# A change to a kernel

A Trainium2 kernel in raw Bass. Each change is traced through the code before it is run; then its result is given, and at the end why.

## The inputs

From the reference program:

~~~python
D_MODEL = 1024
BATCH = 1
SEQ = 512
DEPTH = 1
D_FF = 2816
D_PLE = 256
D_GMLP = D_MODEL
N_SGU_GROUPS = 4
CHUNK = 128
D_POOL = D_MODEL
POOL_WINDOWS = (2, 4, 8, 16)
N_POOL_GROUPS = len(POOL_WINDOWS)
D_IN = 2 * D_GMLP + D_POOL + 2 * D_MODEL
EPS = 1e-6
PLE_DIM = 256
D_MIX = D_MODEL
HEAD_DIM = 64
RMS_EPS = 1e-6
CONV_W = D_MIX // 4
CONV_K = 3
NSA_HEADS = 6
NSA_KV_HEADS = 2
NSA_GROUP = NSA_HEADS // NSA_KV_HEADS
NSA_W = NSA_HEADS * HEAD_DIM
NSA_KV_W = NSA_KV_HEADS * HEAD_DIM
CMP_BLOCK = 32
CMP_STRIDE = 16
SLC_BLOCK = 64
SLC_TOPK = 16
WIN = 512
Q_BLOCK = 128
FORCE_SCORE = 1e4
DIL_PAIRS = ((128, 1), (512, 4), (2048, 16))
DIL_HEADS_PER_PAIR = 2
DIL_HEADS = DIL_HEADS_PER_PAIR * len(DIL_PAIRS)
DIL_W = DIL_HEADS * HEAD_DIM
DIL_BLOCK = 128
IN_SIZES = ((CONV_W,) * 4
            + (NSA_W,) + (NSA_KV_W,) * 6
            + (NSA_HEADS * 3, NSA_W)
            + (DIL_W,) * 4)
D_IN_2 = sum(IN_SIZES)
_drawn_inputs = setup_inputs
def setup_inputs(seed=0):
    out = dict(first_inputs(seed))
    for name, value in second_inputs(seed + 1).items():
        if name != "x":
            out[name + "_2"] = value
    return out
def setup_inputs(seed=0):
    import zlib
    import numpy as np
    out = dict(_drawn_inputs(seed))
    spreads = {}
    factors = {'ffn1_pre_g': 4.346,
     'ffn1_post_g': 6.114,
     'mix_pre_g': 3.965,
     'sgu_norm_g': 23.774,
     'sgu_b': 8.0,
     'pool_scale': 6.094,
     'mix_post_g': 4.649,
     'ffn2_pre_g': 7.28,
     'ffn2_post_g': 8.0,
     'ple_pre_g': 8.0,
     'ple_post_g': 5.193,
     'norm_mix_2': 3.697,
     'conv_b_2': 34.098,
     'cmp_pe_2': 3.257,
     'p_2': 4.297,
     'w_ple_gate_2': 6.116,
     'w_ple_proj_2': 4.275}
    for name, (base, spread) in spreads.items():
        noise = np.random.default_rng([zlib.crc32(name.encode()), seed]).standard_normal(out[name].shape)
        drawn = base * np.exp(spread * noise) if base else spread * noise
        out[name] = __import__('jax').numpy.asarray(drawn.astype(out[name].dtype))
    for name, factor in factors.items():
        out[name] = (out[name] * factor).astype(out[name].dtype)
    return out
~~~

## The kernel

This version passes the check below. Parts that the changes do not touch are left out, as marked.

~~~python
from contextlib import ExitStack
import concourse.bass as bass
from concourse import mybir
F32 = mybir.dt.float32
F32R = mybir.dt.float32r
BF16 = mybir.dt.bfloat16
ALU = mybir.AluOpType
ACT = mybir.ActivationFunctionType
AX = mybir.AxisListType.X
T = 512
D = 1024
KD = D // 128
# ... lines 13 to 23 left out
    def event(self, key, by=1):
        self.n += by
        self.at[key] = self.n
        return self.sem, by
class Idle:
    def then_inc(self, sem, by):
        return self
# ... lines 31 to 33 left out
    def wait_ge(self, signal, key):
        if self.e and self.met.get(signal, 0) < signal.at[key]:
            self.met[signal] = signal.at[key]
            self.e.wait_ge(signal.sem, signal.at[key])
# ... lines 38 to 45 left out
    def tensor_tensor(self, *a):
        return self.e.tensor_tensor(*a) if self.e else Idle()
# ... lines 48 to 77 left out
def two_blocks(nc, A, out):
    ctx = ExitStack()
    with ctx:
# ... lines 81 to 141 left out
        mixr = at("mixr", [128, 4, 256], F32, ah_o + 43008)
# ... lines 143 to 189 left out
        tmps = [tmp_t[:, i, :] for i in range(4)]
# ... lines 191 to 210 left out
        w_lo, x_lo, h_done, f_scaled = signal("w_lo"), signal("x_lo"), signal("h_done"), signal("f_scaled")
        r_done, diag_dve, rpre_done, mixed = signal("r_done"), signal("diag_dve"), signal("rpre_done"), signal("mixed")
# ... lines 213 to 215 left out
        const, gated_done, summed, pool_done = signal("const"), signal("gated_done"), signal("summed"), signal("pool_done")
# ... lines 217 to 234 left out
        PARTS = ((0, 3), (3, 6), (6, 9), (9, 11))
# ... lines 236 to 246 left out
        def ffn_units(name, wg, wu, wd):
            for q, (g0, g1) in enumerate(PARTS):
# ... lines 249 to 413 left out
        def prob(n, j):
            if n < DIL:
                s = 2 * (n % 4) + j
                return (prb[:, s, :] if s < 4 else tmps[s - 4])[:, 0:blocks(n) * 128]
# ... lines 418 to 424 left out
        x0_after = {"s1": "s0", "s2": "s1", "s3": "s2", "s4": "s3"}
# ... lines 426 to 448 left out
        def tensor(pe):
# ... lines 450 to 453 left out
            def gemm(group, x, tiles, by_token=False, order=None, pumps=(), hooks=None, ks=None, head=False, tail=False, banks=G, by_k=False):
# ... lines 455 to 461 left out
                if by_k:
                    del chunks[0:2]
                    for u in range(4):
                        n, kk = first + u // 2, u % 2
                        hi, lo, key = x[u]
                        for wi, xv in ((0, hi), (1, hi), (0, lo)):
                            pe.wait_ge(w_lo if wi else w_hi, n if kk else (n, "half"))
                            ready(x_lo if xv is lo else x_hi, key, None)
# ... lines 470 to 476 left out
                for chunk in chunks:
                    halves_ = (0, 1) if len(chunk) == 2 and not by_token else (None,)
                    parts = [(m, half) for half in halves_ for m in order]
                    for pi, (m, half) in enumerate(parts):
                        for u in chunk:
# ... lines 482 to 484 left out
                            for kk in range(kn):
# ... lines 486 to 492 left out
                                for wi, xv in ((0, hi), (1, hi), (0, lo)):
                                    start = u + kk == 0 and wi == 0 and xv is hi and not half
                                    stop = u + kk == nk - 1 and xv is lo
                                    if xv is lo:
                                        ready(x_lo, key, of)
# ... lines 498 to 504 left out
                                    elif xv is lo and kk == kn - 1 and pi == len(parts) - 1:
# ... lines 506 to 540 left out
            def spread(st):
                pe.wait_ge(r_done, st)
                for i in range(4):
                    t = pe.transpose(X[0 if st == "s4" else 1][:, i * 128:(i + 1) * 128], rtok[:, i:i + 1].to_broadcast([128, 128]), ident[:, :])
                t.then_inc(*spread_done.event(st))
            def pre_hooks(st):
                def sums():
                    pe.wait_ge(const, "ones")
                    pe.wait_ge(h_summed if st == "s4" else summed, (st, 0))
# ... lines 550 to 557 left out
                if st == "s2":
                    return {(6, 0): sums, (6, 1): factor}
                if st == "s4":
                    return {(2, 1): sums, (4, 1): factor}
                return {(6, 1): sums, (6, 2): factor} if st != "s3" else {(6, 1): sums}
# ... lines 563 to 585 left out
            def ffn(name, x, post, hooks, pumps=(), head=False):
                for q, (g0, g1) in enumerate(PARTS):
# ... lines 588 to 597 left out
            def fast(name, q):
# ... lines 599 to 601 left out
                for step, (product, pairs) in enumerate(STEPS):
                    n = first + step
                    pe.wait_ge(w_lo, n)
                    for j, p in enumerate(pairs):
                        key = ((name, q), p, LEFT_OF[product])
                        pe.wait_ge(x_hi, key)
                        pe.wait_ge(x_lo, key)
                        w = down_parts(n, j)
                        for t in range(2):
                            if p == 0 and product in onto:
                                pe.wait_ge(*freed(name, q, onto[product], t))
                            elif p == 0 and product == "P2":
                                if q:
                                    pe.wait_ge(*freed(name, q - 1, "P2", t))
                            elif p == 0:
# ... lines 617 to 625 left out
                            elif t and p == pairs[-1]:
# ... lines 627 to 645 left out
            for c in range(2):
                gemm(("v", c), XT["x1"], 4, by_token=True, head=c == 0,
                     hooks=head_hooks("p1", True, pre_hooks("s1")) if c == 0 else None)
                g_free[:] = [[(activated, ("v", i, c))] for i in range(4)]
            def sgu(j):
# ... lines 651 to 654 left out
                else:
                    pe.wait_ge(rpre_done, "s1")
# ... lines 657 to 672 left out
            def pooled(gi):
                pe.wait_ge(w_lo, ("poolw", gi))
                for n in range(2):
                    for kk in range(2):
                        j = 2 * gi + kk
                        pe.wait_ge(x_lo, ("diff", j))
# ... lines 679 to 720 left out
            ffn("ffn2", XT["x2"], "p3", head_hooks("p2", False, pre_hooks("s2")), (3,), head=True)
            drain(background)
            gemm(("pg", 0), XT["x3"], 4, by_token=True, head=True, hooks=head_hooks("p3", True, pre_hooks("s3")))
            g_free[:] = [[(activated, ("pg", 0, i))] for i in range(4)]
            gemm(("pg", 1), XT["x3"], 4, by_token=True)
            for i in range(4):
                for c in range(2):
# ... lines 728 to 734 left out
                    for k in range(2):
# ... lines 736 to 740 left out
                        pe.wait_ge(x_lo, key)
# ... lines 742 to 748 left out
            gemm(("dq",), XT["x4"], 3, banks=X[1:], hooks=pre_hooks("s4"))
# ... lines 750 to 752 left out
            def score(n, i, k0, q, k):
                nk = (i + 1) * 128 - k0
                o = 0 if n < DIL else place(n).start
                for c0 in range(0, nk, 256):
                    c1 = min(c0 + 256, nk)
                    for j in range(2):
                        if c0 == 0 and n == 0:
                            pe.wait_ge(rooted, "s4")
                            pe.wait_ge(rpre_done, "s4")
                        elif c0 == 0 and n > DIL and o == 0:
                            pe.wait_ge(nm_done, (TURNS[turn_no[n] - 1][-1], j))
                        elif c0 == 0 and n == DIL:
                            pe.wait_ge(mixed, ("cmp", j))
                        elif c0 == 0 and n < DIL:
# ... lines 767 to 783 left out
            def dilated():
# ... lines 785 to 789 left out
                def weigh(n):
                    i, gi = pairs_dil[n]
                    bank = G[3] if i % 2 else X[3]
                    if gi == 0:
                        if i == 0:
                            pe.wait_ge(scaled, ("p", 1))
                        elif i == 1:
# ... lines 797 to 984 left out
            def to_token(i, c):
                if c:
                    pe.wait_ge(*kept(i, 0))
                elif i < 2:
                    pe.wait_ge(exp_done, (PAIRS - 1, 1))
                elif i == 2:
# ... lines 991 to 1036 left out
        def scalar(act):
# ... lines 1038 to 1081 left out
            def cross(st, pre, gain, head, factor):
# ... lines 1083 to 1092 left out
                                   ACT.Square).then_inc(*squared.event((key, b, half)))
                if st == "p4":
                    split_hi()
                factor(0)
                norm_f(st, 0)
                if st != "p4":
                    split_hi()
                factor(1)
                norm_f(st, 1)
                factor(2)
                take(0, 0)
                take(1, 0)
                take(2, 0)
                norm_f(st, 2)
                take(3, 0)
                factor(3)
                norm_f(st, 3)
                take(4, 0)
                take(5, 0)
                square_h(0, 0)
                take(0, 1)
                take(1, 1)
                square_h(1, 0)
                take(2, 1)
                take(3, 1)
                split_hi()
                take(4, 1)
                take(5, 1)
                take(6, 0)
                take(7, 0)
                square_h(2, 0)
                square_h(3, 0)
                take(6, 1)
                take(7, 1)
                split_hi()
                for b in range(4):
                    square_h(b, 1)
                ahead(first + 2)
                if pre != "s4":
                    root(pre, "acc")
            def start_hi(k):
                act.wait_ge(h_done, ("x0", k))
                act.wait_ge(scaled, "g")
                act.activation(xh[:, k, :], hs[k], ACT.Copy, scale=col("ffn1_pre_g", k)).then_inc(*x_hi.event(("x0", k)))
            def root(st, key):
                act.wait_ge(sum_done, (st, key))
                act.activation(rtok[:, :], X[0][:, 0:4], ACT.Sqrt, bias=eps[:, 0:1], scale=1.0 / D).then_inc(*rooted.event(st))
            def sqrt_soon():
                act.wait_ge(const, "eps")
                act.activation(lnr[:, 0:1], eps[:, 0:1], ACT.Sqrt)
            def ffn(name, post, pre, gain, head, hooks, pumps=(), first=0):
                def left(q, g, piece):
                    pair, s = g - PARTS[q][0], 2 * (g % 2)
                    if piece == "a":
                        act.wait_ge(gated_done, (name, g, 0))
                        to, src = mixh[:, pair, 0, :], tmps[s][:, 0:256]
                    elif piece == "b":
                        act.wait_ge(gated_done, (name, g, 1))
                        to, src = mixh[:, pair, 1:3, :].rearrange("p a t -> p (a t)"), tmps[s + 1]
                    else:
                        act.wait_ge(mixed, (name, g, "S4"))
                        to, src = (v.rearrange("p a t -> p (a t)") for v in (mixh[:, pair, 3:7, :], mixr[:, :, :]))
                    act.activation(to, src, ACT.Copy).then_inc(*x_hi.event(((name, q), pair, piece)))
                def gather(q, product, bank):
                    half, c, sign = ADDS_TO[product]
                    for t in range(2):
                        act.wait_ge(acc_done, ((name, "fast", q, product), t))
                        act.activation(ft(t + 2 * half, c), bank[t][:, :], ACT.Copy,
                                       scale=float(sign)).then_inc(*taken.event((name, q, product, t)))
                for q, (g0, g1) in enumerate(PARTS):
                    for g in range(g0, g1):
                        if g or not first:
                            along((name, "gu", g), 4, ahead, background, pumps if g else (), hooks if g == 0 else None)
                        if q < 3 and g == g1 - 1:
                            ahead(plan[name, "fast", q][0])
                        for p in range(2):
                            s = acts[2 * (g % 2) + p]
                            act.wait_ge(scaled, (name, g, p))
                            act.activation(s, s, ACT.Silu).then_inc(*activated.event((name, g, p)))
                        if q < 3:
                            left(q, g, "a")
                            left(q, g, "b")
                            if g == g1 - 1:
                                ahead(plan[name, "fast", q][0] + 1)
                            left(q, g, "s")
                            continue
                        for p in range(2):
                            act.wait_ge(gated_done, (name, g, p))
                            operand(HT[name], 2 * (g - g0) + p, tmps[2 * (g % 2) + p])
                    if q < 3:
                        for step in range(len(STEPS)):
                            ahead(plan[name, "fast", q][0] + step)
                            if q == 0:
                                for after, product, bank in ((4, "P1", G[0:2]), (6, "P5", G[2:4]), (8, "P6", G[0:2])):
                                    if step == after:
                                        gather(q, product, bank)
                        if q == 0:
                            gather(q, "P4", G[0:2])
                        continue
                    for c in range(2):
                        along((name, "dn", c), 4, ahead, leave=c)
                        if c:
                            sqrt_soon()
                            break
                        for i in range(4):
                            act.wait_ge(f_scaled, (name, 1, c, i))
                            square_f(post, c, i)
                def factor(i):
                    act.wait_ge(f_scaled, (name, 1, 1, i))
                    square_f(post, 1, i)
                    root_f(post, i)
                cross(post, pre, gain, head, factor)
            def split_half(n, kk):
                act.wait_ge(raw_in[n], n)
                act.activation(whi[:, n, kk * 512:(kk + 1) * 512], raw[:, n, kk * 512:(kk + 1) * 512],
                               ACT.Copy).then_inc(*w_hi.event(n if kk else (n, "half")))
            act.wait_ge(turned, 0)
            act.wait_ge(scaled, "g")
            act.activation(xh[:, 0, :], X[0][:, :], ACT.Copy, scale=col("ffn1_pre_g", 0)).then_inc(*x_hi.event(("x0", 0)))
            split_half(0, 0)
            start_hi(1)
# ... lines 1214 to 1243 left out
            ffn("ffn1", "p1", "s1", "mix_pre_g", ("v", 0), hooks)
            for c in range(2):
                if c:
                    along(("v", c), 4, ahead)
                for i in range(4):
                    act.wait_ge(acc_done, (("v", c), i))
                    act.wait_ge(r_done, "s1")
# ... lines 1251 to 1256 left out
            def sgu(j):
                act.wait_ge(gated_done, ("sgu", j))
                operand(AT["a"], j, tmps[j % 4])
# ... lines 1260 to 1285 left out
            def pooled(gi):
                for n in range(2):
                    di = 2 * gi + n
                    s = tmps[2 * (gi % 2) + n]
                    act.wait_ge(pooled_done, di)
                    act.wait_ge(pooled_done, 2 * gi + 1)
                    if gi >= 2:
                        act.wait_ge(x_lo, ("b", di - 4))
# ... lines 1294 to 1313 left out
            for c in range(2):
                gate("gb", c, (1, 3))
                along(("ob", c), 4, ahead)
                for m in range(4):
                    act.wait_ge(gated_done, ("y", 4 * c + m))
                    operand(AT["y"], 4 * c + m, tmps[m])
# ... lines 1320 to 1329 left out
            cross("p2", "s2", "ffn2_pre_g", ("ffn2", "gu", 0), factor_wo)
            ahead(plan["ffn2", "gu", 0][0] + 3)
            def embed(p):
                for k in range(2):
                    act.wait_ge(scaled, (p, k))
                    operand(PT[p], k, tmps[2 + k])
                    yield
            background.append(embed("p"))
            ffn("ffn2", "p3", "s3", "ple_pre_g", ("pg", 0), None, (3,), 1)
            def gate_by_token(c, i, dst):
                act.wait_ge(acc_done, (("pg", c), i))
                act.wait_ge(r_done, "s3")
# ... lines 1342 to 1360 left out
            cross("p4", "s4", "norm_mix_2", ("dv",), factor_pg)
            def take_dv():
                for i in range(4):
                    act.wait_ge(acc_done, (("dv",), i))
                    act.wait_ge(r_done, "s4")
                    act.activation(dv[:, i, :], G[i][:, 0:384], ACT.Copy, scale=rtok[:, i:i + 1]).then_inc(*taken.event(("dv", i)))
            ahead(plan["dv",][0] + 3)
            along(("dq",), 3, ahead, hooks={(2, 1): lambda: root("s4", "acc"), (4, 0): take_dv})
# ... lines 1369 to 1429 left out
            def sparse():
# ... lines 1431 to 1438 left out
                def weigh(n):
                    r_, i, b = pairs_sp[n - DIL]
                    if i == 3 and b == 1:
                        act.wait_ge(mixed, ("ob", r_))
                        operand(AT["o"], 2 + r_, tmps[2])
# ... lines 1444 to 1484 left out
            for name, m, n in tiles_in:
# ... lines 1486 to 1497 left out
                if (name, m) == ("dz", 1):
                    for j in range(2):
                        act.wait_ge(mixed, ("z", j))
                        operand(AT["o"], j, tmps[j])
# ... lines 1502 to 1506 left out
            for j in range(3):
                act.wait_ge(mixed, ("dz", j))
                operand(AT["o"], 5 + j, tmps[(0, 1, 3)[j]])
# ... lines 1510 to 1582 left out
        def vector(dve):
            background = []
            split = {"n": 0, "reach": 0}
            def split_lo():
# ... lines 1587 to 1590 left out
                if n in made:
# ... lines 1592 to 1596 left out
                    dve.tensor_tensor(down_lo(n), down_source(n), ring(whi, n).bitcast(F32), ALU.subtract).then_inc(*w_lo.event(n))
                    return
                hi, lo = parts_of(n)
                dve.tensor_tensor(lo[:, 0:size], raw[:, n % SLOTS, 0:size], hi[:, 0:size].bitcast(F32),
                                  ALU.subtract).then_inc(*w_lo.event(n))
# ... lines 1602 to 1604 left out
            def operand(x, k, src):
                hi, lo, key = x[k]
                dve.wait_ge(x_hi, key)
                dve.tensor_tensor(lo, src, hi.bitcast(F32), ALU.subtract).then_inc(*x_lo.event(key))
            def operand_scaled(x, k, gain):
                hi, lo, key = x[k]
                dve.wait_ge(x_hi, key)
                dve.scalar_tensor_tensor(lo, hs[k], col(gain, k), hi.bitcast(F32), ALU.mult,
                                         ALU.subtract).then_inc(*x_lo.event(key))
# ... lines 1614 to 1620 left out
            def pre_hooks(st):
# ... lines 1622 to 1626 left out
                return {(6, 0): sums, (6, 2): spread} if st != "s3" else {(6, 0): sums}
# ... lines 1628 to 1635 left out
            def cross(st, pre, post_gain, gain, head, evict):
# ... lines 1637 to 1648 left out
                def lo(k, half):
                    dve.wait_ge(x_hi, (key, k, half))
                    c = slice(half * 256, half * 256 + 256)
                    dve.scalar_tensor_tensor(x[k][1][:, c], part(k, half), col(gain, k), x[k][0][:, c].bitcast(F32), ALU.mult,
                                             ALU.subtract).then_inc(*x_lo.event((key, k, half)))
# ... lines 1654 to 1727 left out
                lo(7, 0)
                lo(6, 1)
                lo(7, 1)
                split_lo()
                if pre == "s4":
                    ahead(first + 2)
                    for half in range(2):
                        sum_pair(half, 0, 1)
                        sum_pair(half, 2, 3)
                        sum_last(half)
                        ahead(first + 3)
                    return
                sum_pair(1, 0, 1)
                sum_pair(1, 2, 3)
                sum_last(1)
                ahead(first + 2)
                inverse(pre)
                ahead(first + 3)
                if pre != "s3":
                    dve.wait_ge(spread_done, pre)
                    dve.tensor_copy(rpre[:, :], X[1][:, :]).then_inc(*rpre_done.event(pre))
            def prepare():
                yield
                yield
                yield
                dve.wait_ge(prep_mm, "cols")
                dve.tensor_copy(cols[:, :], X[2][:, 0:96]).then_inc(*scaled.event("cols"))
                dve.wait_ge(scaled, "cols")
                for n, w in enumerate(("ffn1_post_g", "ffn2_post_g")):
                    dve.tensor_scalar(half[:, 8 * n:8 * n + 8], cols[:, colat[w]:colat[w] + 8], 0.5, None,
                                      ALU.mult).then_inc(*scaled.event(("half", n)))
                yield
                dve.wait_ge(prep_mm, "ws")
                dve.tensor_copy(wst[:, :, :].rearrange("p g s -> p (g s)"), X[2][:, :]).then_inc(*scaled.event("ws"))
                yield
                yield
                yield
                for n in range(2):
                    dve.wait_ge(prep_mm, ("onehot", n))
                    dve.tensor_scalar(scr[:, 0, 128 + n * 128:256 + n * 128], X[3 - n][:, n * 128:n * 128 + 128], -1.0, -NEG,
                                      ALU.add, ALU.mult).then_inc(*scaled.event(("md", n)))
                yield
            def ffn(name, st, post, pre, gains, head, hooks, pumps=(), first=0):
                def evict(c, i):
                    dve.wait_ge(acc_done, ((name, "dn", c), i))
                    dve.wait_ge(*added_last(name, c, i))
                    dve.tensor_tensor(ft(i, c), G[i][:, :], ft(i, c), ALU.add).then_inc(*f_scaled.event((name, 1, c, i)))
                def left_lo(q, g, piece):
                    pair, s = g - PARTS[q][0], 2 * (g % 2)
                    key = ((name, q), pair, piece)
                    dve.wait_ge(x_hi, key)
                    if piece == "a":
                        to, src, hi = mixl[:, pair, 0, :], tmps[s][:, 0:256], mixh[:, pair, 0, :]
                    elif piece == "b":
                        to, hi = (v[:, pair, 1:3, :].rearrange("p a t -> p (a t)") for v in (mixl, mixh))
                        src = tmps[s + 1]
                    else:
# ... lines 1785 to 1803 stand in the diff
                        to = ft(t + 2 * half, c)
                        dve.wait_ge(acc_done, ((name, "fast", q, product), t))
                        dve.wait_ge(*added_before(name, q, product, t))
                        dve.tensor_tensor(to, to, bank[t][:, :],
                                          ALU.add if sign > 0 else ALU.subtract).then_inc(*f_scaled.event((name, q, product, t)))
                for q, (g0, g1) in enumerate(PARTS):
                    for g in range(g0, g1):
                        group = (name, "gu", g)
                        if g or not first:
                            along(group, 4, ahead, background, pumps if g else (), hooks if g == 0 else None)
                        if q < 3 and g == g1 - 1:
                            ahead(plan[name, "fast", q][0])
                        for p in range(2):
                            slot = 2 * (g % 2) + p
                            dve.wait_ge(acc_done, (group, p))
                            if g >= 2:
                                dve.wait_ge(gated_done, (name, g - 2, p))
                            elif name == "ffn2" and g == 1:
                                dve.wait_ge(x_lo, ("p", p))
                            dve.wait_ge(rpre_done, st)
                            dve.tensor_tensor(acts[slot], G[p][:, :], rpre[:, :], ALU.mult).then_inc(*scaled.event((name, g, p)))
                            dve.wait_ge(acc_done, (group, 2 + p))
                            dve.tensor_tensor(tmps[slot], G[2 + p][:, :], rpre[:, :],
# ... lines 1827 to 1833 stand in the diff
                            left_lo(q, g, "s")
                            continue
                        for p in range(2):
                            operand(HT[name], 2 * (g - g0) + p, tmps[2 * (g % 2) + p])
                    if q < 3:
                        for step in range(len(STEPS)):
                            ahead(plan[name, "fast", q][0] + step)
                            for after, product, bank in ((4, "P1", G[0:2]), (5, "P2", X[0:2]), (6, "P5", G[2:4]),
                                                         (8, "P6", G[0:2]), (11, "P7", G[0:2]), (12, "P3", G[2:4])):
                                if step == after and (q or product in ("P2", "P7", "P3")):
                                    gather(q, product, bank)
                        if q:
                            gather(q, "P4", G[0:2])
                        continue
                    for c in range(2):
                        along((name, "dn", c), 4, ahead, leave=c)
                        if c == 0:
                            for i in range(4):
                                evict(0, i)
                cross(post, pre, *gains, head, lambda i: evict(1, i))
            def start_lo(k):
                operand_scaled(XT["x0"], k, "ffn1_pre_g")
            dve.wait_ge(prep_mm, "g")
            dve.tensor_copy(cols[:, 0:8], X[2][:, 0:8]).then_inc(*scaled.event("g"))
            dve.wait_ge(scaled, "g")
            def split_half(n, kk):
                dve.wait_ge(w_hi, n if kk else (n, "half"))
                c = slice(kk * 512, (kk + 1) * 512)
                dve.tensor_tensor(wlo[:, n, c], raw[:, n, c], whi[:, n, c].bitcast(F32),
                                  ALU.subtract).then_inc(*w_lo.event(n if kk else (n, "half")))
            turn(1)
            dve.wait_ge(x_hi, ("x0", 0))
            turn(0)
            split_half(0, 0)
            dve.wait_ge(h_done, ("x0", 0))
            start_lo(0)
            start_lo(1)
            split_half(0, 1)
            turn(2)
            turn(3)
            split_half(1, 0)
            start_lo(2)
            start_lo(3)
            split_half(1, 1)
            split["n"] = 2
            def second():
                split_lo()
                turn(4)
                turn(5)
                start_lo(4)
                start_lo(5)
            def third():
                split_lo()
                turn(6)
                turn(7)
                start_lo(6)
                start_lo(7)
# ... lines 1891 to 1894 left out
            ffn("ffn1", "s0", "p1", "s1", (lambda m: half[:, m:m + 1], "mix_pre_g"), ("v", 0), hooks, (1,))
# ... lines 1896 to 1908 left out
            for i in range(4):
                dve.tensor_scalar(vtok[:, i, :], vtok[:, i, :], mv[:, i, 0:1], lnr[:, i:i + 1], ALU.subtract,
                                  ALU.mult).then_inc(*mixed.event(("ln", i)))
            def sgu(j):
                s = tmps[j % 4].rearrange("p (i t) -> p i t", i=4)
# ... lines 1914 to 1918 left out
                operand(AT["a"], j, tmps[j % 4])
                yield
            for c in range(2):
                along(("u", c), 4, ahead, background, (1, 3))
                drain(background)
                for m in range(4):
                    dve.wait_ge(acc_done, (("u", c), m))
                    if c:
                        dve.wait_ge(gated_done, ("sgu", m))
                    dve.wait_ge(rpre_done, "s1")
                    dve.tensor_tensor(acts[m], G[m][:, :], rpre[:, :], ALU.mult).then_inc(*scaled.event(("u", 4 * c + m)))
                background.extend(sgu(4 * c + m) for m in range(4))
            def windows(c):
                def lo(j):
                    dve.wait_ge(x_hi, ("diff", j))
                    dve.tensor_tensor(bl[:, j, :], diff[:, j, :], bh[:, j, :].bitcast(F32),
                                      ALU.subtract).then_inc(*x_lo.event(("diff", j)))
                for m in range(4):
# ... lines 1937 to 1943 left out
                    dve.wait_ge(pool_done, ("window", j))
                    dve.scalar_tensor_tensor(t, src[:, 16:528], 1.0 / w, cpad[:, m, 16:528], ALU.mult,
                                             ALU.subtract).then_inc(*mixed.event(("mean", j)))
# ... lines 1947 to 1951 left out
                    dve.tensor_tensor(t[:, 0:w - 1], src[:, 16:15 + w], cpad[:, m, 16:15 + w],
                                      ALU.subtract).then_inc(*mixed.event(("diff", j)))
                    if not c:
                        dve.wait_ge(w_hi, ("poolw", m))
                        dve.tensor_tensor(poolw_lo[:, m, :], poolw[:, m, :, :].rearrange("p k c -> p (k c)"),
                                          poolw_hi[m // 2][:, m % 2, :].bitcast(F32),
                                          ALU.subtract).then_inc(*w_lo.event(("poolw", m)))
# ... lines 1959 to 1962 left out
            def pooled(gi):
                dve.wait_ge(pooled_done, 2 * gi + 1)
                for n in range(2):
                    operand(BT, 2 * gi + n, tmps[2 * (gi % 2) + n])
                yield
            for c in range(2):
                along(("cin", c), 4, ahead, background, (1, 3))
                drain(background)
                dve.wait_ge(pool_done, "pad")
# ... lines 1972 to 1982 left out
            for c in range(2):
                gate("ga", "s1", c, (1, 3))
# ... lines 1985 to 1994 left out
            for c in range(2):
                gate("gb", "s1", c, (1, 3))
                along(("ob", c), 4, ahead)
                for m in range(4):
                    dve.wait_ge(activated, ("gb", 4 * c + m))
                    dve.wait_ge(acc_done, (("ob", c), m))
                    dve.tensor_tensor(tmps[m], G[m][:, :], acts[m], ALU.mult).then_inc(*mixed.event(("yb", 4 * c + m)))
                for m in range(4):
                    operand(AT["y"], 4 * c + m, tmps[m])
            def evict_wo(c, i):
                dve.wait_ge(acc_done, (("wo", c), i))
                dve.wait_ge(gated_done, ("y", KD - 1))
# ... lines 2007 to 2011 left out
            cross("p2", "s2", lambda m: col("mix_post_g", m), "ffn2_pre_g", ("ffn2", "gu", 0), lambda i: evict_wo(1, i))
            def embed(p):
                for k in range(2):
                    dve.wait_ge(prep_mm, (p, k))
                    dve.tensor_copy(tmps[2 + k], X[3][:, :]).then_inc(*scaled.event((p, k)))
                    operand(PT[p], k, tmps[2 + k])
                    yield
            background.append(embed("p"))
            ffn("ffn2", "s2", "p3", "s3", (lambda m: half[:, 8 + m:9 + m], "ple_pre_g"), ("pg", 0), None, (3,), 1)
# ... lines 2021 to 2028 left out
            cross("p4", "s4", lambda m: col("ple_post_g", m), "norm_mix_2", ("dv",), evict_pg)
            def take_factors():
                dve.wait_ge(spread_done, "s4")
                dve.tensor_copy(rpre[:, :], X[0][:, :]).then_inc(*rpre_done.event("s4"))
            for name, dst, by, banks in (("dq", dq, 0.125, X[1:]), ("dk", dk, 1.0, G)):
                along((name,), 3, ahead, hooks={(2, 2): lambda: inverse("s4"), (6, 0): take_factors} if name == "dq" else None)
                for m in range(3):
                    dve.wait_ge(acc_done, ((name,), m))
                    dve.wait_ge(rpre_done, "s4")
                    dve.scalar_tensor_tensor(dst[:, m, :], banks[m][:, :], by, rpre[:, :], ALU.mult,
                                             ALU.mult).then_inc(*stored.event((name, m)))
            def score(n):
                for j in range(2):
# ... lines 2042 to 2047 left out
                    elif n >= DIL and turn_no[n] >= 2:
# ... lines 2049 to 2068 left out
            def dilated():
# ... lines 2070 to 2095 left out
                for n in range(DIL):
# ... lines 2097 to 2099 left out
                    elif n < 9:
# ... lines 2101 to 2109 left out
            def compress():
# ... lines 2111 to 2143 left out
                dve.tensor_tensor(pc, pc, mx.unsqueeze(2).to_broadcast([128, 24, 31]),
                                  ALU.subtract).then_inc(*mixed.event("cmp_max"))
                yield
                yield
            def sparse():
# ... lines 2149 to 2183 left out
                def weigh(n):
                    r_, i, b = pairs_sp[n - DIL]
                    if i == 3 and b == 1:
                        dve.wait_ge(o_done, n)
                        dve.wait_ge(mixed, ("nz", r_))
                        dve.tensor_tensor(tmps[2], (G[3] if r_ % 2 else X[3])[:, :], nz[:, r_, :],
                                          ALU.mult).then_inc(*mixed.event(("ob", r_)))
                        operand(AT["o"], 2 + r_, tmps[2])
# ... lines 2192 to 2226 left out
            def conv(m, step):
# ... lines 2228 to 2232 left out
                elif step == 1:
                    dve.wait_ge(mixed, ("conv", m, 0))
                    dve.tensor_scalar(cv, u, w[2], col("conv_b_2", m), ALU.mult, ALU.add).then_inc(*mixed.event(("conv", m, 1)))
                elif step == 2:
# ... lines 2237 to 2243 left out
            for t_no, (name, m, n) in enumerate(tiles_in):
# ... lines 2245 to 2259 left out
                elif name == "kv":
                    store(kvn[:, m, :])
                elif name == "nz":
                    store(nz[:, m, :], 0.5)
                elif name in "bc":
                    store((cab if name == "b" else cac)[:, m, :])
                elif name == "h":
                    dve.wait_ge(mixed, ("nz", 2 * m))
                    store(acts[2 * m])
                elif name == "z":
# ... lines 2270 to 2272 left out
                else:
                    if m == 0:
                        for j in range(2):
                            dve.wait_ge(gated_done, ("z", j))
                            silu(tmps[j], acts[2 * j], tmps[j], ("z", j))
# ... lines 2278 to 2282 left out
                if (name, m) == ("dz", 1):
                    for j in range(2):
                        operand(AT["o"], j, tmps[j])
            drain(background)
            for j in range(3):
                s = tmps[(0, 1, 3)[j]]
                dve.wait_ge(gated_done, ("dz", j))
                silu(s, dtanh[j], s, ("dz", j))
            for j in range(3):
                operand(AT["o"], 5 + j, tmps[(0, 1, 3)[j]])
# ... lines 2293 to 2312 left out
            def mix(c, i, bank, c0=0, c1=512, key=None):
# ... lines 2314 to 2318 left out
                dve.tensor_tensor(tmps[i][:, c0:c1], bank[:, c0:c1], acts[i][:, c0:c1],
# ... lines 2320 to 2322 left out
                dve.tensor_tensor(ft(i, c)[:, c0:c1], ft(i, c)[:, c0:c1], tmps[i][:, c0:c1],
# ... lines 2324 to 2368 left out
        def gpsimd(pool):
# ... lines 2370 to 2374 left out
                    pool.wait_ge(squared, (key, b, 0))
                    if b > 1:
                        pool.wait_ge(summed, (st, 0, b - 1))
                    pool.tensor_tensor(acc[:, 0, 0, :], acc[:, 0, 0, :], acc[:, 0, b, :],
                                       ALU.add).then_inc(*summed.event((st, 0, b)))
                pool.wait_ge(summed, (st, 0, 3))
                pool.tensor_tensor(acc[:, 0, 0, 0:256], acc[:, 0, 0, 0:256], acc[:, 0, 0, 256:512],
                                   ALU.add).then_inc(*summed.event((st, 0)))
            def pieces(dst, src, sig, key):
                pool.dma_start(dst, src).then_inc(*sig.event(key, 16))
            def prepare():
                pieces(wsr[:, :, :], A["sgu_w"][0].rearrange("g t s -> t g s"), ws_in, "ws")
                pieces(sgub[:, :, :].rearrange("p g t -> p (g t)"),
                       A["sgu_b"].rearrange("a g t -> a (g t)").partition_broadcast(128), sgub_in, "sgub")
                pool.wait_ge(ws_in, "ws")
                for g in range(4):
                    t = pool.affine_select(out=wsr[:, g, :], in_=wsr[:, g, :], pattern=[[-1, 128]], channel_multiplier=1,
                                           compare_op=ALU.is_ge, fill=0.0, base=0)
                t.then_inc(*const.event("ws"))
                for t in range(15):
                    k = pool.memset(inv[:, t:t + 1], 1.0 / (t + 1))
                k.then_inc(*const.event("inv"))
                yield
                yield
                yield
                yield
                yield
                keep = dict(compare_op=ALU.is_ge, fill=NEG, base=0)
                zero = scr[:, 0, 0:128]
                zc = scr[:, 0, 0:124].rearrange("p (i n) -> p i n", i=4)
                pool.memset(zero, 0.0).then_inc(*const.event("zero"))
                pool.wait_ge(const, "zero")
                pool.memset(mcaus[:, 0:3, :], 0.0)
                pool.affine_select(out=mcaus[:, 3, :], in_=zero, pattern=[[-1, 128]], channel_multiplier=1,
                                   **keep).then_inc(*const.event("caus"))
                pool.affine_select(out=mband[:, 0, :], in_=zero, pattern=[[1, 128]], channel_multiplier=-1, **keep)
                pool.wait_ge(const, "caus")
                pool.tensor_copy(mband[:, 1, :], mcaus[:, 3, :])
                pool.affine_select(out=mcmp[:, :, :], in_=zc, pattern=[[128, 4], [-16, 31]], channel_multiplier=1,
                                   compare_op=ALU.is_ge, fill=NEG, base=-31)
                for n, d in enumerate((4, 16)):
                    oh = scr[0:d, 1, n * 128:n * 128 + 128].rearrange("p (a b) -> p a b", b=d)
                    pool.memset(oh, 0.0).then_inc(*const.event(("empty", n)))
                    pool.wait_ge(const, ("empty", n))
                    pool.affine_select(out=oh, in_=oh, compare_op=ALU.not_equal, fill=1.0, base=0,
                                       pattern=[[0, 128 // d], [1, d]], channel_multiplier=-1).then_inc(*const.event(("onehot", n)))
                yield
                yield
                for n, md in enumerate((md4, md16)):
                    mt = scr[:, 0, 128 + n * 128:256 + n * 128]
                    pool.wait_ge(scaled, ("md", n))
                    for b in range(3):
                        pool.tensor_copy(md[:, b, :], mt)
                    t = pool.affine_select(out=md[:, 3, :], in_=mt, pattern=[[-1, 128]], channel_multiplier=1, **keep)
                t.then_inc(*const.event("masks"))
                pool.wait_ge(const, "masks")
                pool.wait_ge(prep_mm, "ws")
# ... lines 2432 to 2437 stand in the diff
                    pool.wait_ge(down_in[p], (name, q))
                    if read:
                        pool.wait_ge(w_lo, unit_of(name, q, read, p))
                    else:
                        pool.wait_ge(w_summed, (name, q, "T1", p))
                    pool.tensor_tensor(down_block(p, to), down_block(p, to), down_block(p, by),
                                       ALU.add).then_inc(*w_summed.event((name, q, into, p)))
                for q, (g0, g1) in enumerate(PARTS):
                    for g in range(g0, g1):
                        along((name, "gu", g), 4, ahead, background, pumps if g else (), hooks if g == 0 else None)
                        if q < 3 and g == g1 - 1:
                            total(q, "T1", 0)
                            total(q, "T1", 1)
                        for p in range(2):
                            slot = 2 * (g % 2) + p
# ... lines 2453 to 2458 stand in the diff
                            total(q, into, p)
            pool.memset(ident[:, :], 0.0).then_inc(*const.event("blank"))
            pool.wait_ge(const, "blank")
            pool.affine_select(out=ident[:, :], in_=ident[:, :], compare_op=ALU.not_equal, fill=1.0, base=0,
                               pattern=[[-1, 128]], channel_multiplier=1).then_inc(*const.event("ident"))
            pool.memset(ones[:, :], 1.0).then_inc(*const.event("ones"))
            pool.memset(eps[:, :], EPS).then_inc(*const.event("eps"))
            background.append(prepare())
            ffn("ffn1", (1,), None)
            gather_first("s1", "x1")
            for c in range(2):
                for m in range(4):
                    j = 4 * c + m
                    pool.wait_ge(mixed, ("sgu", j))
                    pool.wait_ge(activated, ("u", j))
                    pool.tensor_tensor(tmps[j % 4], tmps[j % 4], acts[j % 4], ALU.mult).then_inc(*gated_done.event(("sgu", j)))
            pool.wait_ge(sgu_done, 7)
            pool.memset(cpad[:, :, 0:16], 0.0).then_inc(*pool_done.event("pad"))
            for c in range(2):
                for m in range(4):
                    j = 4 * c + m
                    gi = j // 2
                    lo, src = 0, cpad[:, m, :]
                    pool.wait_ge(scaled, ("c", j))
                    if j:
                        pool.wait_ge(mixed, ("diff", j - 1))
                    for n in range(gi + 1):
                        dst, sh = csum[:, n % 2, :], 1 << n
                        lo += sh
                        key = ("window", j) if n == gi else ("window", j, n)
                        if n:
                            pool.wait_ge(pool_done, ("window", j, n - 1))
                        pool.tensor_tensor(dst[:, lo:528], src[:, lo:528], src[:, lo - sh:528 - sh],
                                           ALU.add).then_inc(*pool_done.event(key))
                        src = dst
            for j in range(KD):
                pool.wait_ge(mixed, ("yb", j))
                pool.tensor_tensor(tmps[j % 4], tmps[j % 4], fs[j], ALU.add).then_inc(*gated_done.event(("y", j)))
            pool.wait_ge(x_lo, ("y", 7))
            pool.wait_ge(acc_done, (("ob", 1), 3))
            pieces(prow1[:, :, :], A["p"][0, 0].rearrange("(i p) c -> p i c", p=128), p_in, "p")
            gather_first("s2", "x2")
            ffn("ffn2", (), None)
            gather_first("s3", "x3")
            pool.wait_ge(h_done, ("x4", 7, 1))
            pool.wait_ge(sum_done, ("s4", "acc"))
            pool.memset(stat[:, :], 0.0).then_inc(*const.event("stat"))
            pool.memset(sq_t[:, :, :], 0.0)
            pool.memset(vcs[:, :], 0.0).then_inc(*const.event("zeros"))
            for kv in range(2):
                pool.wait_ge(stored, ("q", kv))
                for g in range(2):
                    pieces(w1s[64 * g:64 * g + 64, kv, :, :], A["cmp_w1_2"][0, kv].rearrange("(l e) o -> e l o", e=64), w1_in, "w1")
            for g in range(2):
                pieces(w2s[64 * g:64 * g + 64, :, :], A["cmp_w2_2"][0].rearrange("v e o -> e v o"), w2_in, "w2")
            for g in range(2):
                pieces(perow[:, :, g, :], A["cmp_pe_2"][0].rearrange("v l e -> l v e"), pe_in, "pe")
            for m in range(2):
                pool.wait_ge(mixed, ("conv", m, 3))
                pool.tensor_tensor(ccv[:, m, :], ccv[:, m, :], cab[:, m, :], ALU.mult).then_inc(*pool_done.event(("conv", m)))
                pool.wait_ge(stored, ("z", m))
                pool.wait_ge(pool_done, ("conv", m))
                pool.tensor_tensor(tmps[m], acts[1 + 2 * m], ccv[:, m, :], ALU.mult).then_inc(*gated_done.event(("z", m)))
            for j in range(3):
                pool.wait_ge(stored, ("dz", j))
                if j < 2:
                    pool.wait_ge(x_lo, ("o", j))
                pool.tensor_tensor(tmps[(0, 1, 3)[j]], acts[j], odil[:, j, :], ALU.mult).then_inc(*gated_done.event(("dz", j)))
            for k in (0, 1, 2, 3, 4, 5, 6, 7):
                pool.wait_ge(x_lo, ("o", k))
            pieces(prow[:, :, :], A["p_2"][0, 0].rearrange("(i p) c -> p i c", p=128), p_in, "p2")
            pieces(grow[:, :], A["norm_final_2"].rearrange("(a c) -> a c", a=1).partition_broadcast(128), gain_in, "gain")
        def sync(sp):
# ... lines 2532 to 2550 left out
            def send_down(name, q, row):
                if q:
                    sp.wait_ge(*read_of(plan[name, "fast", q - 1][0] + len(STEPS) - 1))
                elif name == "ffn1":
# ... lines 2555 to 2558 left out
                r0 = PARTS[q][0] * 256 + row * 128
# ... lines 2560 to 2562 left out
            down_after = {plan[name, "gu", PARTS[q][0]][0] + 4 + row: (name, q, row)
# ... lines 2564 to 2625 left out
~~~

## The check

Each version is built for the chip and then run in the instruction-level simulator with its race detector on. The run must end, and the outputs must be finite and agree with the reference within bounds. A version can fail by a data race, a semaphore race, a deadlock, NaN or inf, wrong values, a read of memory that it has not written, or a refusal by the build. The simulator fills memory that was never written with NaN and refuses most reads of bytes that still belong to an earlier tile.

## Change 1, to the kernel above

~~~diff
--- before.py
+++ after.py
@@ -1785,19 +1785,6 @@
                         to, hi = (v[:, pair, 3:7, :].rearrange("p a t -> p (a t)") for v in (mixl, mixh))
                         src = mixr[:, :, :].rearrange("p a t -> p (a t)")
                     dve.tensor_tensor(to, src, hi.bitcast(F32), ALU.subtract).then_inc(*x_lo.event(key))
-                def left_sums(g):
-                    s = 2 * (g % 2)
-                    a11, a21 = tmps[s][:, 0:256], tmps[s][:, 256:512]
-                    a12, a22 = tmps[s + 1][:, 0:256], tmps[s + 1][:, 256:512]
-                    s1, s2, s3, s4 = (mixr[:, k, :] for k in range(4))
-                    dve.wait_ge(gated_done, (name, g, 0))
-                    dve.tensor_tensor(s3, a11, a21, ALU.subtract).then_inc(*mixed.event((name, g, "S3")))
-                    dve.wait_ge(gated_done, (name, g, 1))
-                    dve.tensor_tensor(s1, a21, a22, ALU.subtract).then_inc(*mixed.event((name, g, "S1")))
-                    dve.wait_ge(mixed, (name, g, "S1"))
-                    dve.tensor_tensor(s2, s1, a11, ALU.subtract).then_inc(*mixed.event((name, g, "S2")))
-                    dve.wait_ge(mixed, (name, g, "S2"))
-                    dve.tensor_tensor(s4, s2, a12, ALU.add).then_inc(*mixed.event((name, g, "S4")))
                 def gather(q, product, bank):
                     half, c, sign = ADDS_TO[product]
                     for t in range(2):
@@ -1827,7 +1814,6 @@
                                               ALU.mult).then_inc(*scaled.event((name, g, 2 + p)))
                         if q < 3:
                             left_lo(q, g, "a")
-                            left_sums(g)
                             left_lo(q, g, "b")
                             if g == g1 - 1:
                                 ahead(plan[name, "fast", q][0] + 1)
@@ -2432,6 +2418,23 @@
                 pieces(poolw[:, :, :, :], A["pool_w"][0].rearrange("g (k p) d -> p g k d", p=128), poolw_in, "poolw")
                 yield
             def ffn(name, pumps, hooks):
+                def left_sums(q, g):
+                    s = 2 * (g % 2)
+                    a11, a21 = tmps[s][:, 0:256], tmps[s][:, 256:512]
+                    a12, a22 = tmps[s + 1][:, 0:256], tmps[s + 1][:, 256:512]
+                    s1, s2, s3, s4 = (mixr[:, k, :] for k in range(4))
+                    if g > PARTS[q][0]:
+                        pool.wait_ge(x_lo, ((name, q), g - PARTS[q][0] - 1, "s"))
+                    elif q:
+                        pool.wait_ge(x_lo, ((name, q - 1), 2, "s"))
+                    pool.wait_ge(gated_done, (name, g, 0))
+                    pool.tensor_tensor(s3, a11, a21, ALU.subtract).then_inc(*mixed.event((name, g, "S3")))
+                    pool.wait_ge(gated_done, (name, g, 1))
+                    pool.tensor_tensor(s1, a21, a22, ALU.subtract).then_inc(*mixed.event((name, g, "S1")))
+                    pool.wait_ge(mixed, (name, g, "S1"))
+                    pool.tensor_tensor(s2, s1, a11, ALU.subtract).then_inc(*mixed.event((name, g, "S2")))
+                    pool.wait_ge(mixed, (name, g, "S2"))
+                    pool.tensor_tensor(s4, s2, a12, ALU.add).then_inc(*mixed.event((name, g, "S4")))
                 def total(q, into, p):
                     to, by, read = {"T1": ("P1", "P7", "P1"), "T2": ("P1", "P3", "P5"), "T3": ("P7", "P3", None),
                                     "T4": ("P1", "P2", "P6")}[into]
@@ -2453,6 +2456,8 @@
                             pool.wait_ge(activated, (name, g, p))
                             pool.wait_ge(scaled, (name, g, 2 + p))
                             pool.tensor_tensor(tmps[slot], tmps[slot], acts[slot], ALU.mult).then_inc(*gated_done.event((name, g, p)))
+                        if q < 3:
+                            left_sums(q, g)
                     if q < 3:
                         for into, p in (("T2", 0), ("T2", 1), ("T1", 2), ("T3", 0), ("T3", 1), ("T2", 2), ("T3", 2),
                                         ("T4", 0), ("T4", 1), ("T4", 2)):
~~~

### Trace

1. The hunks, in order.
- Hunk 1 deletes the vector queue's `left_sums(g)`: four `dve.tensor_tensor` into `mixr`, waits on `gated_done` (name, g, 0) and (name, g, 1), self-waits on `mixed` S1 and S2, and four `mixed.event` increments.
- Hunk 2 deletes its call between `left_lo(q, g, "a")` and `left_lo(q, g, "b")`.
- Hunk 3 adds `left_sums(q, g)` to the gpsimd queue: the same four operations on `tmps` and `mixr`, the same keys on `mixed`, and new waits on `x_lo` for the previous "s" piece.
- Hunk 4 calls it for `q < 3`, after the two gating products of each g.

2. Operands. `a11` and its fellows are `[128, 256]` halves of SBUF `tmps`; `s1` to `s4` are `mixr[:, k, :]`, from a tile `[128, 4, 256]` in F32. All are SBUF, so the rule that GpSimd cannot access PSUM is not touched. `pool.tensor_tensor` with an ADD or multiply already occurs, and SUBTRACT is an ordinary elementwise operation. No space is added. Operand legality closes.

3. Is `mixr` overwritten while the previous group's sums are still read? Its readers outside gpsimd are ACT's `left(q, g, "s")`, which copies `mixr` into `mixh[:, pair, 3:7, :]`, and the vector's `left_lo(q, g, "s")`, which reads `mixr` after `x_hi`. At g=0, q=0 there is no new wait. At g=1, `PARTS[0][0]` is 0, so gpsimd waits for `x_lo` ((name, 0), 0, "s"). At g=3, q=1, it waits for ((name, 0), 2, "s"), the last pair of part 0. At g=8, q=2, it waits for pair 1 of that part. The vector's increment at that key follows ACT's through `dve.wait_ge(x_hi, key)`, so both readers are covered. What occupied those bytes before ffn2's g=0 stands in omitted lines; that question is left there.

4. Are `tmps` reused too early? For g=2 the vector writes `tmps[0]` again. Its program has passed `left_lo(q, 0, "s")`, which waits for `x_hi` "s". ACT posts that only after `act.wait_ge(mixed, (name, g, "S4"))`, and S4 is the last of the four sums. The reads of `tmps` by the sums therefore end before the rewrite, provided the wait on S4 really means S4. That proviso depends on the counting of `mixed`.

5. Within gpsimd, S2 reads `s1`, and S4 reads `s2`. Each core owns its own partitions, and the code also waits on `mixed` S1 and S2. Those waits depend on the same counting.

6. How does `mixed` count? `event` does `self.n += by`, `self.at[key] = self.n`, and returns `self.sem, by`. There is one counter and one semaphore per signal, and the number bound to a `mixed` key, where each increment is 1, is its position in the order in which Python calls `event`. A wait is `self.e.wait_ge(signal.sem, signal.at[key])`. ACT's body needs `at` for keys made in the vector's body; `Idle` and the test `if self.e` show a pass with no engine that fills `at` first. The bodies are separate functions, `vector(dve)` and `gpsimd(pool)`, each traced from beginning to end, so the numbers of one body form a block. The driver and lines 13 to 23 are left out, so which block comes first is not printed.

7. Who increments `mixed`? In the printed vector code: ("ln", i), ("mean", j), ("diff", j), ("yb", j), "cmp_max", ("ob", r_), and ("conv", m, 0..). ACT and PE only wait on it in the printed lines. In the earlier kernel the S keys were also the vector's, so every printed increment came from one in-order queue and the numbers matched execution. Now gpsimd adds 4 per group: 9 groups (0 to 8) in ffn1 give 36, and ffn2 gives another 36, 72 in all. The other increments stay on the vector queue. A single count now has to match two queues.

8. Case A: the vector body is numbered before gpsimd, as they stand in the file. Let V be the vector's total for the whole kernel, which includes at least 4 "ln", 8 "mean", 8 "diff" and 8 "yb". Then ("ffn1", 0, "S3") is V+1, S1 is V+2, S2 is V+3 and S4 is V+4. At run time gpsimd does S3 and S1 for g=0 and the semaphore stands at 2, since no printed vector `mixed` increment precedes ffn1. Gpsimd next executes `pool.wait_ge(mixed, (name, g, "S1"))`, meaning at least V+2.

9. Can the vector supply the missing V? Its ffn1 loop at g=0 reaches `left_lo(q, g, "s")`, which waits on `x_hi` "s". ACT posts it only after `mixed` reaches S4, V+4. The vector's ("ln", 0) comes after the whole `ffn("ffn1", ...)`. So gpsimd waits on the vector's later increments, the vector waits on ACT, and ACT waits on the same count. Nothing moves.

10. Case B: gpsimd is numbered first. Its S keys are 1 to 36 for ffn1 and 37 to 72 for ffn2, and the vector's keys begin at 73. Part ffn1 runs, leaving the semaphore at 36. If no left-out vector line increments `mixed` before "ln", the vector then posts its "ln" increments, 37 to 40, while `at[("ln", 3)]` is 76. Later gpsimd waits for ("sgu", 0) at 77 or more, in `pool.wait_ge(mixed, ("sgu", j))`. The missing 36 come from ffn2's `left_sums`, which lie behind that wait in gpsimd's own program. The vector waits on `gated_done` ("sgu", m) in its second "u" round, so it cannot make up the difference. This order stops as well.

11. Is there instead a semaphore race first? In case A only gpsimd ever increments `mixed` before the stop, in one queue, so no wait is satisfied by rival increments. In case B, ffn1's increments are ordered before the vector's "ln" ones by the S4 chain to `x_lo` "s". The numbers are wrong before two producers actually overlap.

12. The remaining place: new `x_lo` waits against gpsimd's `total`. `x_lo` is incremented in printed lines only by the vector queue, and ((name, q-1), 2, "s") precedes the next part in that queue. No further cycle appears there.

13. Weighing: buffer reuse is guarded in steps 3 and 4, and operands are legal. The fault is that `mixed`, a single counter with numbers fixed by trace order, now has two producing engines. Under either numbering the run should stop, most probably in ffn1's group 0, with gpsimd at its S1 wait, ACT at S4 and the vector at `x_hi` "s". The forecast is a deadlock. A semaphore race report is the second possibility, should the detector object to the shared semaphore itself.

Verdict before the run: it deadlocks (chance of passing: 4 in 100).

### Result

The version deadlocked.

~~~text
DeadlockException: Deadlock detected!
simulate(): machine quiescent with 53 timeline(s) still parked — deadlock:
  core 0 I-1065: parked on SemWait { wait: SyncWait { sync_type: semaphore, id: 154, ant_name: Some("mixed"), wait_mode: sem_ge_imm, wait_value: Some(80), wait_reg: None }, receive_overhead_ns: 8 }
  core 0 I-2058: parked on SemWait { wait: SyncWait { sync_type: semaphore, id: 154, ant_name: Some("mixed"), wait_mode: sem_ge_imm, wait_value: Some(74), wait_reg: None }, receive_overhead_ns: 7 }
  core 0 I-339: parked on SemWait { wait: SyncWait { sync_type: semaphore, id: 119, ant_name: Some("unit_read"), wait_mode: sem_ge_imm, wait_value: Some(65), wait_reg: None }, receive_overhead_ns: 0 }
[cut]
~~~

## Trying a fix

Step 10 found it: gpsimd's 72 S keys likely take `mixed` numbers 1 to 72, so the printed waits for 74 and 80 likely belong to early vector keys, while ffn1 posts only 36. `unit_read` at 65 is another signal, likely backed up behind them. The S keys need gpsimd's own count, `pool_done`.

~~~diff
--- before.py
+++ after.py
@@ -1151,5 +1151,5 @@
                         to, src = mixh[:, pair, 1:3, :].rearrange("p a t -> p (a t)"), tmps[s + 1]
                     else:
-                        act.wait_ge(mixed, (name, g, "S4"))
+                        act.wait_ge(pool_done, (name, g, "S4"))
                         to, src = (v.rearrange("p a t -> p (a t)") for v in (mixh[:, pair, 3:7, :], mixr[:, :, :]))
                     act.activation(to, src, ACT.Copy).then_inc(*x_hi.event(((name, q), pair, piece)))
@@ -2429,11 +2429,11 @@
                         pool.wait_ge(x_lo, ((name, q - 1), 2, "s"))
                     pool.wait_ge(gated_done, (name, g, 0))
-                    pool.tensor_tensor(s3, a11, a21, ALU.subtract).then_inc(*mixed.event((name, g, "S3")))
+                    pool.tensor_tensor(s3, a11, a21, ALU.subtract).then_inc(*pool_done.event((name, g, "S3")))
                     pool.wait_ge(gated_done, (name, g, 1))
-                    pool.tensor_tensor(s1, a21, a22, ALU.subtract).then_inc(*mixed.event((name, g, "S1")))
-                    pool.wait_ge(mixed, (name, g, "S1"))
-                    pool.tensor_tensor(s2, s1, a11, ALU.subtract).then_inc(*mixed.event((name, g, "S2")))
-                    pool.wait_ge(mixed, (name, g, "S2"))
-                    pool.tensor_tensor(s4, s2, a12, ALU.add).then_inc(*mixed.event((name, g, "S4")))
+                    pool.tensor_tensor(s1, a21, a22, ALU.subtract).then_inc(*pool_done.event((name, g, "S1")))
+                    pool.wait_ge(pool_done, (name, g, "S1"))
+                    pool.tensor_tensor(s2, s1, a11, ALU.subtract).then_inc(*pool_done.event((name, g, "S2")))
+                    pool.wait_ge(pool_done, (name, g, "S2"))
+                    pool.tensor_tensor(s4, s2, a12, ALU.add).then_inc(*pool_done.event((name, g, "S4")))
                 def total(q, into, p):
                     to, by, read = {"T1": ("P1", "P7", "P1"), "T2": ("P1", "P3", "P5"), "T3": ("P7", "P3", None),
~~~

Every printed increment of `pool_done` is on the gpsimd queue, so its numbers follow that queue's order, and `mixed` returns to the vector queue alone. No semaphore or SBUF space is added. The risks are an omitted producer of `pool_done`, and a buffer hazard in `mixr` or `tmps` that the deadlock hid, chiefly at the start of ffn2. The printed waits cover the rest, so a pass is likely. Chance of passing: 84 in 100.

The patched version passed the check.

The pass confirms that splitting the counts removes the deadlock; it does not show whose waits 74 and 80 were. The patched version was not run on a chip. The patch cures the fault, keeps the sums on gpsimd and adds no wait. The cause's numbering guesses at the left-out driver and vector lines. The forecast's "`mixed` returns to the vector queue alone" is shown only for the printed increments. No other printed place needs mending.

## Why change 1 failed

The deciding rule comes from the code: `event` stores the running total in `at[key]`, so a wait for a key is right only where the increments that can run before it reach that number and include the key's own; for increments on compute instructions, one engine's queue, running in traced order, gives that. Before the change every printed `mixed` increment came from the vector queue, whose program order kept the two alike.

A chip would hang too: the wait values are immediates, and the increments that can still run do not reach them (not run).

The trace in hindsight. Steps 6, 7 and 10 decided it.

Step 13 is false in "most probably in ffn1's group 0, with gpsimd at its S1 wait, ACT at S4". Those two waits would be V+2 and V+4, two apart, while the two `mixed` waits in the message are six apart. That fits step 10's numbering, with the stop after ffn1.

Step 10's "37 to 40" and `("ln", 3)` at 76 assume no `mixed` increment in the left-out lines before "ln"; the result does not settle them. Steps 8 to 11 rest on an unseen driver, which step 6 states. Step 13's doubt about a semaphore race report is settled: the run ended in deadlock. The pass of the patched version bears out steps 3 and 4 on buffer reuse, and also the place that step 3 left open.

To carry over. When work moves to another engine, check whether its signal keeps one running count numbered in traced order; if any other engine increments that signal, recount what each wait needs against what all those queues can have completed by then.
